# A change to a kernel

A Trainium2 kernel in raw Bass. Each change is traced through the code before it is run; then its result is given, and at the end why.

## The inputs

From the reference program:

~~~python
D_MODEL = 1024
BATCH = 1
SEQ = 256
DEPTH = 2
HEAD_DIM = 64
ATT_WIDTH = D_MODEL // 2
ATT_HEADS = ATT_WIDTH // HEAD_DIM
SG_WIDTH = D_MODEL // 4
SG_GROUPS = 4
SG_GROUP_DIM = SG_WIDTH // SG_GROUPS
CONV_WIDTH = D_MODEL // 4
MIX_WIDTH = ATT_WIDTH + SG_WIDTH + CONV_WIDTH
Q_OFF = 0
K_OFF = Q_OFF + ATT_WIDTH
V_OFF = K_OFF + ATT_WIDTH
SGU_OFF = V_OFF + ATT_WIDTH
SGV_OFF = SGU_OFF + SG_WIDTH
CA_OFF = SGV_OFF + SG_WIDTH
CG_OFF = CA_OFF + CONV_WIDTH
IN_COLS = CG_OFF + CONV_WIDTH
MOBA_BLOCK = 256
MOBA_TOPK = 3
Q_CHUNK = 128
SG_CHUNK = 128
CONV_TAPS = 31
ROPE_THETA = 10000.0
N_EXPERTS = 16
N_EXPERT_GROUPS = 4
EXPERTS_PER_GROUP = N_EXPERTS // N_EXPERT_GROUPS
TOP_K = 2
D_EXPERT = D_MODEL // 2
LN_EPS = 1e-5
NEG = -1e30
DEEPNORM_ALPHA = (2.0 * DEPTH) ** 0.25
DEEPNORM_BETA = (8.0 * DEPTH) ** -0.25
kernel_name = "hymba_moba_gmlp_conformer_grouped_moe"
_drawn_inputs = setup_inputs
def setup_inputs(seed: int = 0) -> dict:
    key = jax.random.key(seed)
    ks = jax.random.split(key, 24)
    f32 = jnp.float32
    nrm = lambda k, shape, sc: jax.random.normal(k, shape, f32) * sc
    gain = lambda k, shape: 1.0 + 0.02 * jax.random.normal(k, shape, f32)
    return {
        "x": jax.random.normal(ks[0], (BATCH, SEQ, D_MODEL), f32),
        "ln_in_g": gain(ks[1], (D_MODEL,)),
        "ln_in_b": nrm(ks[2], (D_MODEL,), 0.02),
        "w_in": nrm(ks[3], (DEPTH, D_MODEL, IN_COLS), D_MODEL ** -0.5),
        "w_out": nrm(ks[4], (DEPTH, MIX_WIDTH, D_MODEL), MIX_WIDTH ** -0.5 * DEEPNORM_BETA),
        "sg_ln_g": gain(ks[5], (DEPTH, SG_WIDTH)),
        "sg_ln_b": nrm(ks[6], (DEPTH, SG_WIDTH), 0.02),
        "sg_w": nrm(ks[7], (DEPTH, SG_GROUPS, SG_CHUNK, SG_CHUNK), SG_CHUNK ** -0.5),
        "sg_b": gain(ks[8], (DEPTH, SG_GROUPS, SG_CHUNK)),
        "conv_w": nrm(ks[9], (DEPTH, CONV_TAPS, CONV_WIDTH), CONV_TAPS ** -0.5),
        "conv_b": nrm(ks[10], (DEPTH, CONV_WIDTH), 0.02),
        "conv_ln_g": gain(ks[11], (DEPTH, CONV_WIDTH)),
        "conv_ln_b": nrm(ks[12], (DEPTH, CONV_WIDTH), 0.02),
        "ln_mix_g": gain(ks[13], (DEPTH, D_MODEL)),
        "ln_mix_b": nrm(ks[14], (DEPTH, D_MODEL), 0.02),
        "w_router": nrm(ks[15], (D_MODEL, N_EXPERTS), D_MODEL ** -0.5),
        "router_bias": nrm(ks[16], (N_EXPERTS,), 0.01),
        "w_gate": nrm(ks[17], (DEPTH, N_EXPERTS, D_MODEL, D_EXPERT), D_MODEL ** -0.5),
        "w_up": nrm(ks[18], (DEPTH, N_EXPERTS, D_MODEL, D_EXPERT), D_MODEL ** -0.5),
        "w_down": nrm(ks[19], (DEPTH, N_EXPERTS, D_EXPERT, D_MODEL), D_EXPERT ** -0.5 * DEEPNORM_BETA),
        "ln_ffn_g": gain(ks[20], (DEPTH, D_MODEL)),
        "ln_ffn_b": nrm(ks[21], (DEPTH, D_MODEL), 0.02),
    }
def setup_inputs(seed=0):
    import zlib
    import numpy as np
    out = dict(_drawn_inputs(seed))
    spreads = {}
    factors = {'sg_ln_g': 14.596,
     'sg_ln_b': 17.202,
     'sg_b': 4.627,
     'conv_b': 3.012,
     'conv_ln_g': 4.413,
     'conv_ln_b': 8.0}
    for name, (base, spread) in spreads.items():
        noise = np.random.default_rng([zlib.crc32(name.encode()), seed]).standard_normal(out[name].shape)
        drawn = base * np.exp(spread * noise) if base else spread * noise
        out[name] = __import__('jax').numpy.asarray(drawn.astype(out[name].dtype))
    for name, factor in factors.items():
        out[name] = (out[name] * factor).astype(out[name].dtype)
    return out
~~~

## The kernel

This version passes the check below. Parts that the changes do not touch are left out, as marked.

~~~python
import math
from contextlib import ExitStack
import numpy as np
import concourse.bass as bass
from concourse import mybir
ALU = mybir.AluOpType
ACT = mybir.ActivationFunctionType
AX_X = mybir.AxisListType.X
F32 = mybir.dt.float32
BF16 = mybir.dt.bfloat16
I32 = mybir.dt.int32
F32R = mybir.dt.float32r
P = 128
SEQ = 256
TB = SEQ // P
D = 1024
KC = D // P
DEPTH = 2
HD = 64
HEADS = 8
ATT = HEADS * HD
SG = 256
GROUPS = 4
CV = 256
CB = CV // P
TAPS = 31
PAD = TAPS - 1
EXPERTS = 16
EGROUPS = 4
PER_GROUP = EXPERTS // EGROUPS
DE = 512
FC = DE // P
PAIRS = EXPERTS // 2
SLOTS = 64
ROUNDS = SEQ // SLOTS
EPS = 1e-5
NEG = -1e30
ALPHA = (2.0 * DEPTH) ** 0.25
SCALE = HD ** -0.5
BANK = 512
UNIT = 4096
RING = 8
SLABS = 5 + 2
PAIR_UNITS = 6
LAYER_UNITS = SLABS + PAIR_UNITS * PAIRS
SLAB_COLS = [2048, 0, 512, 1536, 1024]
BODY = 4
TURNS = BODY * PAIR_UNITS // RING
ITERS = PAIRS // BODY
assert BODY * PAIR_UNITS % RING == 0
KEEP_START, KEEP_NORM, KEEP_MIX, KEEP_ROUTER, KEEP_SLOTS = 18, 17, 4, 12, 8
TR_ACT, TR_DVE = TB + 3, TB + 1
T_COS, T_SIN, T_IOTA, T_TIE, T_ID, T_BEFORE, T_MASK = 0, 64, 128, 192, 208, 336, 464
T_COLS = T_MASK + 256
OUT_CHUNKS = [4, 5, 6, 7, 0, 1, 2, 3]
SPLITS = 4
LN_TILES = 4 * TB
COL_NORMS = 2 * DEPTH
def constants():
    t = np.zeros((P, T_COLS), np.float32)
    half = HD // 2
    inv = (10000.0 ** (-np.arange(half, dtype=np.float64) / half)).astype(np.float32)
    ang = np.arange(SEQ, dtype=np.float32)[:, None] * inv[None, :]
    for b in range(TB):
        t[:, T_COS + b * half:T_COS + (b + 1) * half] = np.cos(ang[b * P:(b + 1) * P].astype(np.float64))
        t[:, T_SIN + b * half:T_SIN + (b + 1) * half] = np.sin(ang[b * P:(b + 1) * P].astype(np.float64))
    t[:, T_IOTA:T_IOTA + SLOTS] = 1 + np.arange(SLOTS)
    t[:, T_TIE:T_TIE + 16] = (np.arange(4)[None, :] < np.arange(4)[:, None]).reshape(-1)
    r = np.arange(P)
    t[:, T_ID:T_ID + P] = r[:, None] == r[None, :]
    t[:, T_BEFORE:T_BEFORE + P] = r[:, None] < r[None, :]
    t[:, T_MASK + P:T_MASK + 2 * P] = np.where(r[None, :] > r[:, None], np.float32(NEG), np.float32(0))
    return t
def trunk(nc, x, ln_in_g, ln_in_b, w_in, w_out, sg_ln_g, sg_ln_b, sg_w, sg_b, conv_w, conv_b,
          conv_ln_g, conv_ln_b, ln_mix_g, ln_mix_b, w_router, router_bias, w_gate, w_up, w_down,
          ln_ffn_g, ln_ffn_b, table, out):
    with ExitStack() as ctx:
        def sb(name, shape, dt=F32):
            return ctx.enter_context(nc.sbuf_tensor(name, [P] + shape, dt))
        def sem(name):
            return ctx.enter_context(nc.semaphore(name))
        bank = [ctx.enter_context(nc.psum_tensor(f"bank{i}", [P, BANK], F32)) for i in range(8)]
        ring = sb("ring", [RING, UNIT])
        h = sb("h", [TB, D])
        xT = sb("xT", [KC, SEQ])
        xT_at = nc.sbuf_base - 4 * KC * SEQ
        mix = sb("mix", [TB, D])
        normal = mix
        acc = mix
        area_a = sb("area_a", [3072])
        area_a_at = nc.sbuf_base - 4 * 3072
        area_b = sb("area_b", [3072])
        area_b_at = nc.sbuf_base - 4 * 3072
        uv = sb("uv", [TB, 2 * SG])
        v_rows = mix[:, :, 0:ATT]
        glu = sb("glu", [CB, PAD + SEQ])
        conv = mix[:, 0, 0:CB * SEQ].rearrange("p (c t) -> p c t", c=CB)
        ln_par = sb("ln_par", [2, D])
        col_par = sb("col_par", [COL_NORMS, 2, KC])
        sg_ln = sb("sg_ln", [DEPTH, 2, SG])
        cv_ln = sb("cv_ln", [DEPTH, 2, CV])
        sgwT = sb("sgwT", [DEPTH, GROUPS, P])
        sgbT = sb("sgbT", [DEPTH * GROUPS])
        tapsT = sb("tapsT", [CB, DEPTH * TAPS + DEPTH])
        w_rt = sb("w_rt", [KC, EXPERTS])
        r_bias = sb("r_bias", [EXPERTS])
        tab = sb("tab", [T_BEFORE])
        before_bf = sb("before_bf", [P], BF16)
# ... lines 109 to 140 left out
        back = [area_b[:, 1024 + 256 * i:1280 + 256 * i].rearrange("p (b t) -> p b t", b=TB) for i in range(2)]
        pick = area_b[:, 1536:1792].rearrange("p (b s) -> p b s", b=TB)
        pick_w = area_b[:, 1792:2048].rearrange("p (b s) -> p b s", b=TB)
        sgw_rows = area_a[:, 0:1024].rearrange("p (n s) -> p n s", n=DEPTH * GROUPS)
        taps_rows = area_a[0:DEPTH * TAPS + DEPTH, 1024:1280]
        sgb_rows = area_a[0:DEPTH * GROUPS, 1280:1408]
        orders = area_b[:, 0:3 * P]
# ... lines 148 to 152 left out
        w_split = [nc.alloc_sbuf_tensor_at(f"w_split{i}", [P, 2, BANK], F32R,
                                           offset=area_a_at + i * 4096 if i < 3 else area_b_at + 8192)
                   for i in range(SPLITS)]
        ident = tab[:, T_ID:T_ID + P]
# ... lines 157 to 219 left out
        class Pass:
            def __init__(self, name, used_sem, landed_sems, unit0, used0, pair0, rounds):
                self.unit0 = unit0
                self.load0 = unit0 if rounds == 1 and name == "main" else 0
                self.used0 = used0
                self.pair0 = pair0
                self.rounds = rounds
                self.used = used_sem
                self.landed = landed_sems
        def moe_sems(name):
            return {k: sem(f"{name}_{k}") for k in (
                "pick", "gathered", "pick_t", "xe", "back", "silu", "hid", "hid_t", "hidT", "down_half", "y", "comb", "added", "renumber")}
        main_sems = moe_sems("moe")
        passes = []
# ... lines 234 to 241 left out
        def unit_at(n):
            return ring[:, n % RING, :]
        def wait_unit(pe, n):
            pe.wait_ge(landed[n % RING], 16 * (n // RING + 1))
        def bcast_row(ap1d, n):
            return ap1d.rearrange("(a n) -> a n", a=1).to_broadcast([P, n])
        block = ctx.enter_context(nc.Block())
        @block.sync
        def _(sp):
# ... lines 251 to 258 left out
            def load_setup():
                sp.dma_start(ln_par[:, 0, :], bcast_row(ln_in_g, D)).then_inc(par_in, 16)
                sp.dma_start(ln_par[:, 1, :], bcast_row(ln_in_b, D)).then_inc(par_in, 16)
                sp.dma_start(taps_rows[0:DEPTH * TAPS, :], conv_w.rearrange("l k c -> (l k) c")).then_inc(setup_in, 16)
                sp.dma_start(taps_rows[DEPTH * TAPS:, :], conv_b).then_inc(setup_in, 16)
                sp.dma_start(sgb_rows, sg_b.rearrange("l g t -> (l g) t")).then_inc(setup_in, 16)
                sp.dma_start(sgw_rows, sg_w.rearrange("l g t s -> t (l g) s")).then_inc(setup_in, 16)
            def load_small():
                sp.dma_start(orders, table[:, T_BEFORE:T_COLS]).then_inc(small_in, 16)
                sp.dma_start(w_rt[:, :, :], w_router.rearrange("(p c) n -> p c n", c=KC)).then_inc(small_in, 16)
                sp.dma_start(r_bias[:, :], bcast_row(router_bias, EXPERTS)).then_inc(small_in, 16)
                for dst, g, s in ((sg_ln, sg_ln_g, sg_ln_b), (cv_ln, conv_ln_g, conv_ln_b)):
                    for i, src in enumerate((g, s)):
                        sp.dma_start(dst[:, :, i, :],
                                     src.rearrange("(a l) n -> a l n", a=1).to_broadcast([P, DEPTH, SG]))\
                          .then_inc(small_in, 16)
            def load_slab(l, i, n):
# ... lines 276 to 278 left out
                if i < 5:
                    src = w_in[l].rearrange("(p c) n -> p c n", c=KC)[:, :, SLAB_COLS[i]:SLAB_COLS[i] + BANK]
                else:
                    src = w_out[l].rearrange("(c p) n -> p c n", p=P)[:, :, (i - 5) * BANK:(i - 4) * BANK]
                if n == 0:
                    sp.dma_start(dst[:, :, CV:], src[:, :, CV:]).then_inc(first_half_in, 16)
                    sp.dma_start(dst[:, :, 0:CV], src[:, :, 0:CV]).then_inc(landed[0], 16)
                else:
                    sp.dma_start(dst, src).then_inc(landed[n % RING], 16)
            def load_pairs(l, ps, rnd, it):
                for j in range(BODY):
                    first = it * (2 * BODY) + 2 * j
                    for u in range(PAIR_UNITS):
                        k = PAIR_UNITS * j + u
                        turn = rnd * (ITERS * BODY * PAIR_UNITS) + it * (BODY * PAIR_UNITS)
                        sp.wait_ge(ps.used, turn + (ps.used0 + k - RING + 1))
                        half = u // 2 if u < 4 else u - 4
                        if u < 4:
                            w = (w_gate, w_up)[u % 2][l].rearrange("e (p c) n -> p e (c n)", c=KC)
                        else:
                            w = w_down[l].rearrange("e (p c) n -> p e (c n)", c=FC)
                        src = w[:, bass.ds(first, 2), half * 2048:(half + 1) * 2048]
# ... lines 301 to 303 left out
            for l in range(DEPTH):
                main, more = passes[l]
                for i in range(SLABS):
                    load_slab(l, i, l * LAYER_UNITS + i)
                    if l == 0 and i == 0:
                        load_setup()
                    if l == 0 and i == 1:
                        load_small()
                with sp.Fori(0, ITERS) as it:
# ... lines 313 to 327 left out
        def _(pe):
# ... lines 329 to 333 left out
                    pe.transpose(bank[3][:, cb * nt:(cb + 1) * nt], taps_rows[:, cb * P:(cb + 1) * P],
                                 ident[0:nt, 0:nt])
                pe.transpose(bank[3][:, 256:256 + DEPTH * GROUPS], sgb_rows,
                             ident[0:DEPTH * GROUPS, 0:DEPTH * GROUPS]).then_inc(setup_pe, 1)
                for n in range(DEPTH * GROUPS):
                    mm = pe.transpose(bank[6 + n // 4][:, (n % 4) * P:(n % 4 + 1) * P], sgw_rows[:, n, :], ident)
                    if n % 4 == 3:
                        mm.then_inc(setup_pe, 1)
            def keep_clock(at, n):
                for _ in range(n):
                    pe.matmul(bank[at][:, :], ones_bf[:, :], ones_bf[:, :].unsqueeze(1).to_broadcast([P, 4, P]),
                              start=True, stop=True)
            def turn(src, b):
                for half in range(2):
                    dst = bank[2 * b + half]
                    for c in range(4):
                        mm = pe.transpose(dst[:, c * P:(c + 1) * P], src[:, b, 4 * half + c::KC], ident)
                    mm.then_inc(tr_pe, 1)
            def wait_xT(l, stage, b):
                pe.wait_ge(tr_act, TR_ACT * l + (b + 1 if stage == 0 else TB + 2 + b))
                pe.wait_ge(tr_dve, TR_DVE * l + (b + 1 if stage == 0 else TB + b))
            def block_slab(n, b, dst):
                wait_unit(pe, n)
                w = unit_at(n).rearrange("p (c n) -> p c n", c=KC)
                for c in range(KC):
                    mm = pe.matmul(dst[:, :], xT[:, c, b * P:(b + 1) * P], w[:, c, :],
                                   start=c == 0, stop=c == KC - 1)
                if b == TB - 1:
                    mm.then_inc(used, 1)
                return mm
            def product(l, i, b):
                n, k0 = i // KC, i % KC
                if k0 % 4 == 0:
                    pe.wait_ge(x_lo_ready, 2 * TB * l + TB * (k0 // 4) + b + 1)
                pe.wait_ge(w_lo_ready, 2 * KC * l + i + 1)
                w = w_split[i % SPLITS]
                for k, (x, part) in enumerate(((x_hi, 0), (x_hi, 1), (x_lo, 0))):
                    mm = pe.matmul(bank[4 + 2 * b + n][:, :], x[:, k0, b * P:(b + 1) * P], w[:, part, :],
                                   start=k0 == 0 and k == 0, stop=k0 == KC - 1 and k == 2)
                    if k0 == KC - 1 and b == 0 and k == 0:
                        mm.then_inc(used, 1)
                if b == TB - 1:
                    mm.then_inc(chunk_used, 1)
                return mm
            def rows_slab(n, banks):
                for b in range(TB):
                    block_slab(n, b, bank[banks[b]])
            def experts(l, ps, rnd, it):
                s = ps.s
                pairs_before = rnd * PAIRS + it * BODY
                def nth(name, j, k=1, per=1):
                    pe.wait_ge(s[name], pairs_before * per + ((ps.pair0 + j) * per + k))
                def landed_unit(k):
                    at = (ps.unit0 + k) % RING
                    turns = rnd * (ITERS * TURNS * 16) + it * (TURNS * 16)
                    pe.wait_ge(ps.landed[at], turns + 16 * ((ps.load0 + k) // RING + 1))
                    return ring[:, at, :]
                def gather(j):
                    nth("pick", j, 1, 2)
                    for c in range(KC):
                        for b in range(TB):
                            mm = pe.matmul(bank[c // 4][:, (c % 4) * P:(c % 4 + 1) * P], h[:, b, c::KC],
                                           pick[:, b, :], start=b == 0, stop=b == TB - 1)
                        if c % 4 == 3:
                            mm.then_inc(s["gathered"], 1)
                    nth("pick", j, 2, 2)
                    if j >= 2:
                        nth("added", j - 2, 3, 4)
                    elif j == 1:
                        nth("back", 0)
                    for b in range(TB):
                        mm = pe.transpose(bank[7][:, b * P:(b + 1) * P], pick_w[:, b, :], ident)
                    mm.then_inc(s["pick_t"], 1)
                def gate_up(j):
                    for u in range(4):
                        if u % 2 == 0:
                            nth("xe", j, u // 2 + 1, 2)
                        w = landed_unit(PAIR_UNITS * j + u).rearrange("p (e c n) -> p e c n", e=2, c=4)
                        for c in range(4):
                            for e in range(2):
                                k = 4 * (u // 2) + c
                                mm = pe.matmul(bank[2 + u % 2][e * SLOTS:(e + 1) * SLOTS, :],
                                               xe[:, k, e * SLOTS:(e + 1) * SLOTS], w[:, e, c, :],
                                               start=k == 0, stop=k == KC - 1)
                        mm.then_inc(ps.used, 1)
                def turn_hid(j):
                    nth("hid", j)
                    for c in range(FC):
                        mm = pe.transpose(bank[2][:, c * P:(c + 1) * P], hid[:, c::FC], ident)
                    mm.then_inc(s["hid_t"], 1)
                def down(j):
                    nth("hidT", j)
                    for u in range(2):
                        w = landed_unit(PAIR_UNITS * j + 4 + u).rearrange("p (e c n) -> p e c n", e=2, c=2)
                        for n in range(2):
                            for c in range(2):
                                for e in range(2):
                                    k = 2 * u + c
                                    mm = pe.matmul(bank[5 + n][e * SLOTS:(e + 1) * SLOTS, :],
                                                   hidT[:, k, e * SLOTS:(e + 1) * SLOTS],
                                                   w[:, e, c, n * BANK:(n + 1) * BANK],
                                                   start=k == 0, stop=k == FC - 1)
                            if u == 1 and n == 0:
                                mm.then_inc(s["down_half"], 1)
                        mm.then_inc(ps.used, 1)
                def combine(j):
                    nth("back", min(j + 1, BODY - 1))
                    for k in range(4):
                        n, b = k // 2, k % 2
                        if b == 0:
                            nth("y", j, n + 1, 2)
                        if k == 1 and j:
                            nth("added", j - 1, 4, 4)
                        if k >= 2:
                            nth("added", j, k - 1, 4)
                        mm = pe.matmul(bank[(7, 4)[k % 2]][:, :], back[j % 2][:, b, :],
                                       y[:, n * BANK:(n + 1) * BANK], start=True, stop=True)
                        mm.then_inc(s["comb"], 1)
                gather(0)
                for j in range(BODY):
                    gate_up(j)
                    if j:
                        combine(j - 1)
                    elif j < BODY - 1:
                        gather(j + 1)
                    turn_hid(j)
                    if j and j < BODY - 1:
                        gather(j + 1)
                    down(j)
                combine(BODY - 1)
                nth("added", BODY - 1, 4, 4)
            pe.wait_ge(pool_const, 3)
            keep_clock(5, KEEP_START)
            pe.wait_ge(table_in, 16)
            for l in range(DEPTH):
                u0 = l * LAYER_UNITS
                if l:
                    keep_clock(5, KEEP_NORM)
                for b in range(TB):
                    pe.wait_ge(norm_ready, 2 * TB * l + b + 1)
                    turn(normal, b)
                wait_xT(l, 0, TB - 1)
                w = unit_at(u0).rearrange("p (c n) -> p c n", c=KC)
                for k in (2, 3, 0, 1):
                    if l == 0 and k == 2:
                        pe.wait_ge(first_half_in, 16)
                    elif k == (2, 0)[l == 0]:
                        wait_unit(pe, u0)
                    for c in range(KC):
                        mm = pe.matmul(bank[4 + k // 2][:, (k % 2) * SEQ:(k % 2 + 1) * SEQ],
                                       w[:, c, k * P:(k + 1) * P], xT[:, c, :], start=c == 0, stop=c == KC - 1)
                mm.then_inc(used, 1)
                if l == 0:
                    setup()
                rows_slab(u0 + 1, (0, 1))
                if l == 0:
                    pe.wait_ge(setup_copied, 1)
                rows_slab(u0 + 2, (2, 3))
                pe.wait_ge(conv_step, CB * TAPS * (l + 1))
                for b in range(TB):
                    for cb in range(CB):
                        mm = pe.transpose(bank[4][:, b * CV + cb * P:b * CV + (cb + 1) * P],
                                          conv[:, cb, b * P:(b + 1) * P], ident)
                mm.then_inc(convT_pe, 1)
                rows_slab(u0 + 3, (6, 7))
                pe.wait_ge(rot_done, 2 * TB * (l + 1))
                for b in range(TB):
                    for i in range(2):
                        for hp in range(HEADS // 2):
                            mm = pe.transpose(bank[2 * i + b][:, hp * P:(hp + 1) * P],
                                              qk_rows[:, b, i * ATT + hp * P:i * ATT + (hp + 1) * P], ident)
                        mm.then_inc(qkT_pe, 1)
                pe.wait_ge(conv_ln_done, TB * (l + 1))
                block_slab(u0 + 4, 0, bank[4]).then_inc(v0_pe, 1)
                pe.wait_ge(gelu_ready, TB * (l + 1))
                pe.wait_ge(qkT_act, 2 * l + 1)
                pe.wait_ge(qkT_dve, 2 * l + 1)
                for par in range(2):
                    pe.matmul(bank[6 + par][:, :], ident_bf[:, :],
                              mask_bf[:, P:2 * P].unsqueeze(1).to_broadcast([P, 4, P]), start=True, stop=False,
                              skip_group_check=True)
                for hp in range(HEADS // 2):
                    for par in range(2):
                        q = slice(par * HD, (par + 1) * HD)
                        mm = pe.matmul(bank[6 + par][:, hp * P:(hp + 1) * P], qkT[q, 0, hp, 0:P], qkT[q, 1, hp, 0:P],
# ... lines 519 to 543 left out
                for g in range(6):
                    pe.wait_ge(prob_ready, 3 * l + g // 2 + 1)
                    for i in range(4):
                        src = prob0[:, 4 * g + i, :] if g < 2 else prob1[:, 2 * g - 4 + i // 2, (i % 2) * P:(i % 2 + 1) * P]
                        mm = pe.transpose(bank[(g + 6) % 8][:, i * P:(i + 1) * P], src, ident)
                    mm.then_inc(probT_pe, 1)
# ... lines 550 to 583 left out
                for b in range(TB):
                    pe.wait_ge(norm_ready, 2 * TB * l + TB + b + 1)
                    turn(normal, b)
                    if b == 0:
                        keep_clock(5, KEEP_MIX)
                if l == 0:
                    pe.wait_ge(small_in, 16 * 7)
# ... lines 591 to 595 left out
                mm.then_inc(router_pe, 1)
                keep_clock(7, KEEP_ROUTER)
                pe.wait_ge(mask_ready, l + 1)
                pe.wait_ge(casts, 3)
# ... lines 600 to 603 left out
                pe.matmul(bank[5][:, 32:48], ones_bf[:, :], mask_row[:, 1, :], start=False, stop=True)\
                  .then_inc(before_pe, 1)
                keep_clock(7, KEEP_SLOTS)
                main, more = passes[l]
                pe.wait_ge(h_ready, 2 * TB * (l + 1))
# ... lines 609 to 617 left out
        def _(act):
            def next_params(gain, shift, free_after):
                act.wait_ge(h_ready, free_after)
                act.dma_start(ln_par[:, 0, :], bcast_row(gain, D)).then_inc(par_in, 16)
                act.dma_start(ln_par[:, 1, :], bcast_row(shift, D)).then_inc(par_in, 16)
            def scaled_columns(stage, norm, parts):
                for b, half in parts:
                    act.wait_ge(tr_pe, 4 * stage + 2 * b + half + 1)
                    for i in range(4):
                        c = 4 * half + i
                        ins = act.activation(xT[:, c, b * P:(b + 1) * P], bank[2 * b + half][:, i * P:(i + 1) * P],
                                             ACT.Identity, scale=col_par[:, norm, 0, c:c + 1],
                                             bias=col_par[:, norm, 1, c:c + 1])
                    ins.then_inc(tr_act, 1)
            def w_high(l, i):
                n = l * LAYER_UNITS + 5 + i // KC
                if i % KC == 0:
                    act.wait_ge(landed[n % RING], 16 * (n // RING + 1))
                if i >= SPLITS:
                    act.wait_ge(chunk_used, 2 * KC * l + i - SPLITS + 1)
                c = OUT_CHUNKS[i % KC]
                act.activation(w_split[i % SPLITS][:, 0, :], unit_at(n)[:, c * BANK:(c + 1) * BANK], ACT.Copy)\
                   .then_inc(w_hi_ready, 1)
            def x_high(l):
                for half in range(2):
                    for b in range(TB):
                        act.wait_ge(tr_pe, 4 * (3 * l + 1) + TB * half + b + 1)
                        act.activation(x_hi[:, 4 * half:4 * half + 4, b * P:(b + 1) * P],
                                       bank[(5 + 2 * b, b)[half]][:, :].rearrange("p (c t) -> p c t", c=4), ACT.Copy)\
                           .then_inc(x_hi_ready, 1)
            def experts(l, ps, rnd, it):
                s = ps.s
                pairs_before = rnd * PAIRS + it * BODY
                units_before = pairs_before * PAIR_UNITS
                def nth(name, j, k=1, per=1):
                    act.wait_ge(s[name], pairs_before * per + ((ps.pair0 + j) * per + k))
                def tokens(j):
                    for half in range(2):
                        nth("gathered", j, half + 1, 2)
                        act.activation(xe[:, 4 * half:4 * half + 4, :],
                                       bank[half][:, :].rearrange("p (c s) -> p c s", c=4), ACT.Copy)\
                           .then_inc(s["xe"], 1)
                    nth("pick_t", j)
                    act.activation(back[j % 2], bank[7][:, 0:SEQ].rearrange("p (b t) -> p b t", b=TB), ACT.Copy)\
                       .then_inc(s["back"], 1)
                tokens(0)
                for j in range(BODY):
                    act.wait_ge(ps.used, units_before + (ps.used0 + PAIR_UNITS * j + 4))
                    act.activation(silu, bank[2][:, :], ACT.Silu).then_inc(s["silu"], 1)
                    if j < BODY - 1:
                        tokens(j + 1)
                    for n in range(2):
                        if n == 0:
                            nth("down_half", j)
                        else:
                            act.wait_ge(ps.used, units_before + (ps.used0 + PAIR_UNITS * (j + 1)))
                        act.activation(y[:, n * BANK:(n + 1) * BANK], bank[5 + n][:, :], ACT.Copy)\
# ... lines 675 to 677 left out
            for l in range(DEPTH):
# ... lines 679 to 694 left out
                for qb in range(TB):
                    act.wait_ge(max_ready, TB * l + qb + 1)
                    for hd in range(HEADS):
                        if qb == 0:
                            src, dst = bank[6 + hd % 2][:, (hd // 2) * P:(hd // 2 + 1) * P], prob0[:, hd, :]
                        else:
                            src = bank[2 * (hd // 4) + hd % 2][:, (hd // 2 % 2) * SEQ:(hd // 2 % 2 + 1) * SEQ]
                            dst = prob1[:, hd, :]
# ... lines 703 to 733 left out
            def inverse_deviations(n):
                for _ in range(n):
                    i = norms[0]
                    norms[0] += 1
                    pool.wait_ge(ln_var, i + 1)
                    pool.tensor_tensor(rstd[:, i:i + 1], var_eps[:, i:i + 1], half_neg[:, :], ALU.pow)\
                        .then_inc(ln_rstd, 1)
# ... lines 741 to 749 left out
            def gain_and_shift(b, first):
                pool.wait_ge(norm_ready, first + b + 1)
                pool.wait_ge(par_in, 32 * (first // TB + 1))
                pool.tensor_tensor(h[:, b, :], normal[:, b, :], ln_par[:, 0, :], ALU.mult).then_inc(gain_step, 1)
                products[0] += 1
                pool.wait_ge(gain_step, products[0])
                pool.tensor_tensor(h[:, b, :], h[:, b, :], ln_par[:, 1, :], ALU.add).then_inc(h_ready, 1)
            def rotate(l, i):
                for b in range(TB):
                    pool.wait_ge(rot_products, 2 * TB * l + 2 * i + b + 1)
                    a = by_cos[b].rearrange("p (h x d) -> p h x d", h=HEADS, x=2)
                    s = by_sin[b].rearrange("p (h x d) -> p h x d", h=HEADS, x=2)
                    o = qk_rows[:, b, i * ATT:(i + 1) * ATT].rearrange("p (h x d) -> p h x d", h=HEADS, x=2)
                    pool.tensor_tensor(o[:, :, 0, :], a[:, :, 0, :], s[:, :, 1, :], ALU.subtract)
                    pool.tensor_tensor(o[:, :, 1, :], a[:, :, 1, :], s[:, :, 0, :], ALU.add).then_inc(rot_done, 1)
# ... lines 765 to 780 left out
        def _(dve):
            steps = [0]
            def step(ins):
                steps[0] += 1
                ins.then_inc(dve_step, 1)
                dve.wait_ge(dve_step, steps[0])
            norms = [0]
            def norm_stats(src, b, width):
                parts = max(1, width // BANK)
                w = width // parts
                for k in range(parts):
                    ins = dve.bn_stats(stats[:, b, k, :], src[:, k * w:(k + 1) * w])
                step(ins)
                return norm_variance(b, parts)
            def norm_variance(b, parts):
                i = norms[0]
                norms[0] += 1
                step(dve.bn_aggr(mv[:, b, :], stats[:, b, 0:parts, :]))
                dve.tensor_scalar(var_eps[:, i:i + 1], mv[:, b, 1:2], EPS, None, ALU.add).then_inc(ln_var, 1)
                return i
            def norm_apply(i, src, dst, b, gain, shift, signal):
                step(dve.scalar_tensor_tensor(out=dst, in0=src, scalar=mv[:, b, 0:1], in1=gain,
                                              op0=ALU.subtract, op1=ALU.mult))
                dve.wait_ge(ln_rstd, i + 1)
                dve.scalar_tensor_tensor(out=dst, in0=dst, scalar=rstd[:, i:i + 1], in1=shift,
                                         op0=ALU.mult, op1=ALU.add).then_inc(signal, 1)
            def norm_center(i, src, b):
                dve.wait_ge(ln_rstd, i + 1)
                dve.tensor_scalar(normal[:, b, :], src, mv[:, b, 0:1], rstd[:, i:i + 1], ALU.subtract, ALU.mult)\
                   .then_inc(norm_ready, 1)
            def layer_norms(src, dst, gain, shift, width, signal):
                i = [norm_stats(src(b), b, width) for b in range(TB)]
                for b in range(TB):
                    norm_apply(i[b], src(b), dst(b), b, gain, shift, signal)
            def scaled_columns(stage, norm, blocks=range(TB)):
                for b in blocks:
                    dve.wait_ge(tr_pe, 4 * stage + 2 * b + 2)
                    for c in range(4):
                        ins = dve.tensor_scalar(xT[:, 4 + c, b * P:(b + 1) * P], bank[2 * b + 1][:, c * P:(c + 1) * P],
                                                col_par[:, norm, 0, 4 + c:5 + c], col_par[:, norm, 1, 4 + c:5 + c],
                                                ALU.mult, ALU.add)
                    ins.then_inc(tr_dve, 1)
            def w_low(l, i):
                dve.wait_ge(w_hi_ready, 2 * KC * l + i + 1)
                w, c = w_split[i % SPLITS], OUT_CHUNKS[i % KC]
                dve.tensor_tensor(w[:, 1, :], unit_at(l * LAYER_UNITS + 5 + i // KC)[:, c * BANK:(c + 1) * BANK],
                                  w[:, 0, :].bitcast(F32), ALU.subtract).then_inc(w_lo_ready, 1)
            def x_low(l):
                for half in range(2):
                    dve.wait_ge(tr_pe, 4 * (3 * l + 1) + 3 + half)
                    for b in range(TB):
                        dve.wait_ge(x_hi_ready, 2 * TB * l + TB * half + b + 1)
                        dve.tensor_tensor(x_lo[:, 4 * half:4 * half + 4, b * P:(b + 1) * P],
                                          bank[(5 + 2 * b, b)[half]][:, :].rearrange("p (c t) -> p c t", c=4),
                                          x_hi[:, 4 * half:4 * half + 4, b * P:(b + 1) * P].bitcast(F32), ALU.subtract)\
                           .then_inc(x_lo_ready, 1)
            def over_sums(l, qb, h0, h1):
                dve.wait_ge(exp_done, 2 * HEADS * l + HEADS * qb + h1)
                step(dve.reciprocal(row_inv[:, qb, h0:h1], row_sum[:, qb, h0:h1]))
                e = (prob0, prob1)[qb][:, h0:h1, :]
                dve.tensor_tensor(e, e, row_inv[:, qb, h0:h1].unsqueeze(2).to_broadcast([P, h1 - h0, (qb + 1) * P]),
                                  ALU.mult).then_inc(prob_ready, 1)
            def residual(l, b, n):
                half = h[:, b, n * BANK:(n + 1) * BANK]
                step(dve.scalar_tensor_tensor(out=half, in0=half, scalar=ALPHA, in1=bank[4 + 2 * b + n][:, :],
                                              op0=ALU.mult, op1=ALU.add))
                return dve.bn_stats(stats[:, b, n, :], half)
            def rotary_products(l, i):
                for b in range(TB):
                    src = bank[2 * i + b][:, :].rearrange("p (h d) -> p h d", d=HD // 2)
                    if i == 1:
                        dve.wait_ge(rot_done, 2 * TB * l + b + 1)
                    for t0, dst in ((T_COS, by_cos[b]), (T_SIN, by_sin[b])):
                        angle = tab[:, t0 + b * 32:t0 + (b + 1) * 32].unsqueeze(1).to_broadcast([P, 16, 32])
                        ins = dve.tensor_tensor(dst.rearrange("p (h d) -> p h d", d=HD // 2), src, angle, ALU.mult)
                    ins.then_inc(rot_products, 1)
# ... lines 857 to 866 left out
                                       r_bias[:, :].unsqueeze(1).to_broadcast([P, TB, EXPERTS]), ALU.add))
                def ranks(v, n, m, dst):
                    them = v.rearrange("p (g j) -> p g j", j=m).unsqueeze(2).to_broadcast([P, n, m, m])
                    one = v.rearrange("p (g j) -> p g j", j=m).unsqueeze(3).to_broadcast([P, n, m, m])
                    c0 = cmp[:, 0, 0:n * m * m].rearrange("p (g i j) -> p g i j", i=m, j=m)
                    c1 = cmp[:, 1, 0:n * m * m].rearrange("p (g i j) -> p g i j", i=m, j=m)
                    dve.tensor_tensor(c0, them, one, ALU.is_gt)
                    step(dve.tensor_tensor(c1, them, one, ALU.is_equal))
                    step(dve.tensor_tensor(c1, c1, tie.unsqueeze(1).to_broadcast([P, n, m, m]), ALU.mult))
                    step(dve.tensor_tensor(c0, c0, c1, ALU.add))
                    step(dve.tensor_reduce(dst, c0, AX_X, ALU.add))
                ranks(bi, TB * EGROUPS, PER_GROUP, ra.rearrange("p (g j) -> p g j", j=PER_GROUP))
                dve.tensor_scalar(se, ra, 2.0, None, ALU.is_lt)
                step(dve.scalar_tensor_tensor(out=ex, in0=ra, scalar=2.0, in1=bi, op0=ALU.is_lt, op1=ALU.mult))
                step(dve.tensor_reduce(gsum[:, 0, :], ex.rearrange("p (g j) -> p g j", j=PER_GROUP), AX_X, ALU.add))
                ranks(gsum[:, 0, :], TB, EGROUPS, gsum[:, 1, :].rearrange("p (g j) -> p g j", j=EGROUPS))
                chosen = mask_row[:, :, :].rearrange("p b (g j) -> p (b g) j", j=PER_GROUP)
                dve.scalar_tensor_tensor(out=chosen, in0=gsum[:, 1, :].unsqueeze(2).to_broadcast([P, TB * EGROUPS, PER_GROUP]),
                                         scalar=1.0, in1=se.rearrange("p (g j) -> p g j", j=PER_GROUP),
                                         op0=ALU.is_lt, op1=ALU.mult).then_inc(mask_ready, 1)
                dve.wait_ge(mask_ready, l + 1)
                step(dve.tensor_tensor(ra, mask_row[:, :, :].rearrange("p b e -> p (b e)"), sc, ALU.mult))
                step(dve.tensor_reduce(wsum[:, 0, :], rank[:, :, :], AX_X, ALU.add))
                step(dve.reciprocal(wsum[:, 1, :], wsum[:, 0, :]))
                for b in range(TB):
                    dve.tensor_scalar(gate[:, :, b, :], rank[:, b, :].rearrange("p (i e) -> p i e", e=2),
                                      wsum[:, 1, b:b + 1], None, ALU.mult)
                dve.wait_ge(before_pe, l + 1)
                for b in range(TB):
                    dve.scalar_tensor_tensor(out=slot[:, :, b, :],
                                             in0=bank[5][:, b * 16:(b + 1) * 16].rearrange("p (i e) -> p i e", e=2), scalar=1.0,
                                             in1=mask_row[:, b, :].rearrange("p (i e) -> p i e", e=2),
                                             op0=ALU.add, op1=ALU.mult)
                dve.tensor_reduce(fullest[:, l:l + 1], bank[5][:, 32:48], AX_X, ALU.max).then_inc(routed, 1)
                dve.wait_ge(routed, l + 1)
            def experts(l, ps, rnd, it):
                s = ps.s
                pairs_before = rnd * PAIRS + it * BODY
                units_before = pairs_before * PAIR_UNITS
                def nth(name, j, k=1, per=1):
                    dve.wait_ge(s[name], pairs_before * per + ((ps.pair0 + j) * per + k))
                def picks(j):
                    if j:
                        nth("pick_t", j - 1)
                    elif ps.rounds > 1:
                        dve.wait_ge(s["renumber"], rnd + 1)
                    pair = it * BODY + j
                    nums = slot[:, bass.ds(pair, 1), :, :].rearrange("p i b e -> p (i b e)")
                    wts = gate[:, bass.ds(pair, 1), :, :].rearrange("p i b e -> p (i b e)")
                    p3 = pick.rearrange("p b (e s) -> p (b e) s", e=2)
                    w3 = pick_w.rearrange("p b (e s) -> p (b e) s", e=2)
                    dve.tensor_tensor(p3, iota.unsqueeze(1).to_broadcast([P, 4, SLOTS]),
                                      nums.unsqueeze(2).to_broadcast([P, 4, SLOTS]), ALU.is_equal)\
                       .then_inc(s["pick"], 1)
                    nth("pick", j, 1, 2)
                    dve.tensor_tensor(w3, p3, wts.unsqueeze(2).to_broadcast([P, 4, SLOTS]), ALU.mult)\
                       .then_inc(s["pick"], 1)
                def add_back(j):
                    for k in range(4):
                        n, b = k // 2, k % 2
                        nth("comb", j, k + 1, 4)
                        a = acc[:, b, n * BANK:(n + 1) * BANK]
                        dve.tensor_tensor(a, a, bank[(7, 4)[k % 2]][:, :], ALU.add).then_inc(s["added"], 1)
                picks(0)
                for j in range(BODY):
                    if j < BODY - 1:
                        picks(j + 1)
                    nth("silu", j)
                    dve.tensor_tensor(hid, silu, bank[3][:, :], ALU.mult).then_inc(s["hid"], 1)
                    if j:
                        add_back(j - 1)
                    nth("hid_t", j)
                    dve.tensor_copy(hidT, bank[2][:, :].rearrange("p (c s) -> p c s", c=FC)).then_inc(s["hidT"], 1)
                add_back(BODY - 1)
                nth("added", BODY - 1, 4, 4)
            x_norm = []
            for b in range(TB):
                dve.wait_ge(x_in[b], 16)
                x_norm.append(norm_stats(h[:, b, :], b, D))
            for b in range(TB):
                norm_center(x_norm[b], h[:, b, :], b)
            dve.wait_ge(col_par_in, 16 * 6)
            for l in range(DEPTH):
                scaled_columns(3 * l, 2 * l)
                if l == 0:
                    dve.wait_ge(setup_pe, DEPTH + 1)
                    nt = DEPTH * TAPS + DEPTH
                    dve.tensor_copy(tapsT[:, :, :], bank[3][:, 0:CB * nt].rearrange("p (c k) -> p c k", c=CB))
                    dve.tensor_copy(sgbT[:, :], bank[3][:, 256:256 + DEPTH * GROUPS])
                    for n in range(DEPTH):
                        ins = dve.tensor_copy(sgwT[:, n, :, :], bank[6 + n][:, :].rearrange("p (g t) -> p g t", g=GROUPS))
                    ins.then_inc(setup_copied, 1)
                    dve.wait_ge(setup_copied, 1)
                    dve.wait_ge(pool_const, 3)
                dve.wait_ge(sig_ready, l + 1)
                dve.tensor_tensor(glu[:, :, PAD:PAD + SEQ], bank[4][:, :].rearrange("p (c t) -> p c t", c=CB),
                                  conv_sig, ALU.mult).then_inc(glu_ready, 1)
                dve.wait_ge(glu_ready, l + 1)
                dve.wait_ge(h_ready, 2 * TB * l + TB)
                for k in range(TAPS):
                    for cb in range(CB):
                        n = CB * k + cb
                        tap = tapsT[:, cb, l * TAPS + k:l * TAPS + k + 1]
                        src = glu[:, cb, k:k + SEQ]
                        if k == 0:
                            ins = dve.tensor_scalar(conv[:, cb, :], src, tap,
                                                    tapsT[:, cb, DEPTH * TAPS + l:DEPTH * TAPS + l + 1], ALU.mult, ALU.add)
                        else:
                            dve.wait_ge(conv_step, CB * TAPS * l + n - 1)
                            ins = dve.scalar_tensor_tensor(out=conv[:, cb, :], in0=src, scalar=tap,
                                                           in1=conv[:, cb, :], op0=ALU.mult, op1=ALU.add)
                        ins.then_inc(conv_step, 1)
                if l == 0:
                    dve.wait_ge(small_in, 16 * 7)
                    dve.tensor_copy(before_bf[:, :], orders[:, 0:P]).then_inc(casts, 1)
                    dve.tensor_copy(ident_bf[:, :], ident).then_inc(casts, 1)
                    dve.tensor_copy(mask_bf[:, :], orders[:, P:3 * P]).then_inc(casts, 1)
                    dve.wait_ge(casts, 3)
                dve.wait_ge(used, l * LAYER_UNITS + 2)
                rotary_products(l, 0)
                dve.wait_ge(used, l * LAYER_UNITS + 3)
                rotary_products(l, 1)
                dve.wait_ge(convT_pe, l + 1)
                layer_norms(lambda b: bank[4][:, b * CV:(b + 1) * CV], lambda b: mix[:, b, ATT + SG:D],
                            cv_ln[:, l, 0, :], cv_ln[:, l, 1, :], CV, conv_ln_done)
                for b in range(TB):
                    dve.wait_ge(qkT_pe, 4 * l + 2 * b + 2)
                    dve.tensor_copy(qkT[:, 1, :, b * P:(b + 1) * P],
                                    bank[2 + b][:, :].rearrange("p (c t) -> p c t", c=4)).then_inc(qkT_dve, 1)
                dve.wait_ge(gelu_ready, TB * (l + 1))
                layer_norms(lambda b: uv[:, b, SG:2 * SG], lambda b: uv[:, b, SG:2 * SG],
                            sg_ln[:, l, 0, :], sg_ln[:, l, 1, :], SG, sgv_ready)
                for qb in range(TB):
                    for i in range((2, 4)[qb]):
                        dve.wait_ge(scores_pe, 6 * l + 2 * qb + i + 1)
                        if qb == 0:
                            src = bank[6 + i][:, :].rearrange("p (h k) -> p h k", h=4)
                            dst = row_max[:, 0, i::2]
                        else:
                            src = bank[i][:, :].rearrange("p (h k) -> p h k", h=2)
                            dst = row_max[:, 1, 4 * (i // 2) + i % 2:4 * (i // 2) + i % 2 + 3:2]
# ... lines 1008 to 1033 left out
                for b in range(TB):
                    if b == 0:
                        dve.wait_ge(proj_pe, l + 1)
                    else:
                        dve.wait_ge(chunk_used, 2 * KC * (l + 1))
                    step(residual(l, b, 1))
# ... lines 1040 to 1053 left out
                if l < DEPTH - 1:
                    norm = [norm_stats(acc[:, b, :], b, D) for b in range(TB)]
                    for b in range(TB):
                        norm_center(norm[b], acc[:, b, :], b)
                else:
                    dve.wait_ge(par_in, 32 * (2 * l + 3))
                    layer_norms(lambda b: acc[:, b, :], lambda b: h[:, b, :], ln_par[:, 0, :], ln_par[:, 1, :], D,
                                result_ready)
_ORDER = ["x", "ln_in_g", "ln_in_b", "w_in", "w_out", "sg_ln_g", "sg_ln_b", "sg_w", "sg_b", "conv_w", "conv_b",
          "conv_ln_g", "conv_ln_b", "ln_mix_g", "ln_mix_b", "w_router", "router_bias", "w_gate", "w_up", "w_down",
          "ln_ffn_g", "ln_ffn_b"]
def kernel(**inputs):
# ... lines 1066 to 1069 left out
    for name in _ORDER:
        a = np.ascontiguousarray(inputs[name])
        arrays[f"in_{name}"] = a
        args.append(nc.dram_tensor(f"in_{name}", a.shape, mybir.dt.from_np(a.dtype), kind="ExternalInput").ap())
    arrays["in_table"] = constants()
    args.append(nc.dram_tensor("in_table", (P, T_COLS), F32, kind="ExternalInput").ap())
    args.append(nc.dram_tensor("out_0", (1, SEQ, D), F32, kind="ExternalOutput").ap())
    trunk(nc, *args)
    r = run_bass_kernel_spmd(nc, [arrays], core_ids=[0])
    return r.results[0]["out_0"]
~~~

## The check

Each version is built for the chip and then run in the instruction-level simulator with its race detector on. The run must end, and the outputs must be finite and agree with the reference within bounds. A version can fail by a data race, a semaphore race, a deadlock, NaN or inf, wrong values, a read of memory that it has not written, or a refusal by the build. The simulator fills memory that was never written with NaN and refuses most reads of bytes that still belong to an earlier tile.

## Change 1, to the kernel above

~~~diff
--- before.py
+++ after.py
@@ -48,7 +48,7 @@
 TURNS = BODY * PAIR_UNITS // RING
 ITERS = PAIRS // BODY
 assert BODY * PAIR_UNITS % RING == 0
-KEEP_START, KEEP_NORM, KEEP_MIX, KEEP_ROUTER, KEEP_SLOTS = 18, 17, 4, 12, 8
+KEEP_START, KEEP_NORM, KEEP_MIX, KEEP_ROUTER, KEEP_SLOTS = 18, 17, 9, 12, 6
 TR_ACT, TR_DVE = TB + 3, TB + 1
 T_COS, T_SIN, T_IOTA, T_TIE, T_ID, T_BEFORE, T_MASK = 0, 64, 128, 192, 208, 336, 464
 T_COLS = T_MASK + 256
@@ -388,14 +388,17 @@
                     turns = rnd * (ITERS * TURNS * 16) + it * (TURNS * 16)
                     pe.wait_ge(ps.landed[at], turns + 16 * ((ps.load0 + k) // RING + 1))
                     return ring[:, at, :]
-                def gather(j):
-                    nth("pick", j, 1, 2)
-                    for c in range(KC):
+                def gather(j, halves=(0, 1)):
+                    if 0 in halves:
+                        nth("pick", j, 1, 2)
+                    for c in range(4 * halves[0], 4 * halves[-1] + 4):
                         for b in range(TB):
                             mm = pe.matmul(bank[c // 4][:, (c % 4) * P:(c % 4 + 1) * P], h[:, b, c::KC],
                                            pick[:, b, :], start=b == 0, stop=b == TB - 1)
                         if c % 4 == 3:
                             mm.then_inc(s["gathered"], 1)
+                    if 1 not in halves:
+                        return
                     nth("pick", j, 2, 2)
                     if j >= 2:
                         nth("added", j - 2, 3, 4)
@@ -407,6 +410,8 @@
                 def gate_up(j):
                     for u in range(4):
                         if u % 2 == 0:
+                            if j == 0 and u == 2:
+                                gather(0, (1,))
                             nth("xe", j, u // 2 + 1, 2)
                         w = landed_unit(PAIR_UNITS * j + u).rearrange("p (e c n) -> p e c n", e=2, c=4)
                         for c in range(4):
@@ -436,9 +441,9 @@
                             if u == 1 and n == 0:
                                 mm.then_inc(s["down_half"], 1)
                         mm.then_inc(ps.used, 1)
-                def combine(j):
+                def combine(j, parts=range(4)):
                     nth("back", min(j + 1, BODY - 1))
-                    for k in range(4):
+                    for k in parts:
                         n, b = k // 2, k % 2
                         if b == 0:
                             nth("y", j, n + 1, 2)
@@ -449,16 +454,22 @@
                         mm = pe.matmul(bank[(7, 4)[k % 2]][:, :], back[j % 2][:, b, :],
                                        y[:, n * BANK:(n + 1) * BANK], start=True, stop=True)
                         mm.then_inc(s["comb"], 1)
-                gather(0)
+                gather(0, (0,))
                 for j in range(BODY):
                     gate_up(j)
-                    if j:
+                    if j == 0:
+                        gather(1, (0,))
+                    elif j < BODY - 1:
                         combine(j - 1)
+                    else:
+                        combine(j - 1, (0, 1))
+                    turn_hid(j)
+                    if j == 0:
+                        gather(1, (1,))
                     elif j < BODY - 1:
                         gather(j + 1)
-                    turn_hid(j)
-                    if j and j < BODY - 1:
-                        gather(j + 1)
+                    else:
+                        combine(j - 1, (2, 3))
                     down(j)
                 combine(BODY - 1)
                 nth("added", BODY - 1, 4, 4)
@@ -921,8 +932,8 @@
                     nth("pick", j, 1, 2)
                     dve.tensor_tensor(w3, p3, wts.unsqueeze(2).to_broadcast([P, 4, SLOTS]), ALU.mult)\
                        .then_inc(s["pick"], 1)
-                def add_back(j):
-                    for k in range(4):
+                def add_back(j, parts=range(4)):
+                    for k in parts:
                         n, b = k // 2, k % 2
                         nth("comb", j, k + 1, 4)
                         a = acc[:, b, n * BANK:(n + 1) * BANK]
@@ -934,9 +945,11 @@
                     nth("silu", j)
                     dve.tensor_tensor(hid, silu, bank[3][:, :], ALU.mult).then_inc(s["hid"], 1)
                     if j:
-                        add_back(j - 1)
+                        add_back(j - 1, (0, 1) if j == BODY - 1 else range(4))
                     nth("hid_t", j)
                     dve.tensor_copy(hidT, bank[2][:, :].rearrange("p (c s) -> p c s", c=FC)).then_inc(s["hidT"], 1)
+                    if j == BODY - 1:
+                        add_back(j - 1, (2, 3))
                 add_back(BODY - 1)
                 nth("added", BODY - 1, 4, 4)
             x_norm = []
~~~

### Trace

1. The diff by hunk:
   - `KEEP_MIX` goes from 4 to 9 and `KEEP_SLOTS` from 8 to 6: repeat counts of dummy matmuls into banks 5 and 7.
   - `gather` takes `halves`: `pick`, `pick_w`, `h`, banks 0, 1, 7, semaphores `pick`, `gathered`, `pick_t`.
   - `gate_up(0)` issues `gather(0, (1,))` before unit 2.
   - `combine` takes `parts`: banks 7 and 4, `y`, `back`, semaphore `comb`.
   - The PE body loop is reordered: `gather(1)` is split around `turn_hid(0)`, and `combine(2)` around `turn_hid(3)`.
   - `add_back` takes `parts`. At j=3 the DVE does parts 0 and 1 before `hid_t`, and parts 2 and 3 after writing `hidT`.

2. KEEP counts. `keep_clock` has no semaphore, and the diff alters only its trip count. The mix call follows `norm_ready` for block 0, and that norm consumes the residual, whose read of `bank[4 + 2 * b + n]` includes bank 5 for b=0. The slots call uses bank 7, which the first `pick_w` transpose overwrites later on the same PE. No semaphore value shifts.

3. `gather(0, (0,))`. `range(0, 4)` gives c=0..3 into bank 0 with one `gathered` increment, after `nth("pick", 0, 1, 2)`. `gather(0, (1,))` gives `range(4, 8)`, c=4..7 into bank 1, a second `gathered`, the wait on pick 2, transposes into bank 7 and `pick_t`. Totals per pair stay at 2 `gathered` and 1 `pick_t`.

4. Can `gate_up(0)` starve on `xe`? Unit 0 waits for xe 1, which ACT `tokens(0)` gives after gathered 1. Unit 2 waits for xe 2, needing gathered 2, which is now issued immediately ahead of that wait. There is no cycle. The open accumulations are in banks 2 and 3, while the inserted matmuls write banks 1 and 7, so no `start` clears their written-bits: the Trainium skill's PSUM page limits that clear to the output's own bank and quadrants.

5. Is `pick` overwritten before the late half reads it? DVE `picks(1)` first takes `nth("pick_t", 0)`, incremented after the inserted matmuls and transposes. The skill's TensorE page says matmuls complete in program order, so the increment covers both halves' reads. Closed.

6. `gather(1, (0,))` overwrites bank 0 after `gate_up(0)`; ACT's read of bank 0 is covered by the passed xe 1 wait. `gather(1, (1,))` overwrites bank 1, whose reader is covered by xe 2. Its pick 1 wait was taken in the first half on the same queue. Its bank 7 transposes follow `nth("back", 0)`, covering ACT's prior read. ACT `tokens(1)` rewrites `xe` only after `used` reaches the four units of pair 0.

7. Deadlock at j=0. PE reaches `turn_hid(0)`, needing hid(0). DVE needs pick_t(0) for `picks(1)` and then silu(0); ACT issues silu(0) after `used`+4, before `tokens(1)`. After hid_t(0), DVE writes `hidT`, PE issues the second half of gather 1, ACT finishes `tokens(1)`, and `down(0)` supplies `down_half`. It advances.

8. Middle trips. At j=1, PE runs `gate_up(1)`, `combine(0)`, `turn_hid(1)`, `gather(2)`, `down(1)`. The gather waits added(0, 3), the DVE read of bank 7 at k=2, before transposing there. At j=2 `gather(3)` waits added(1, 3). Then `combine(j)` at k=0 writes bank 7 only after `nth("back", ...)` covers ACT's read. So in these trips the bank 7 reuse between successive combines rests on the gather's `added` wait.

9. Last trip, progress. PE: `gate_up(3)`, combine(2) k=0,1, `turn_hid(3)`, combine(2) k=2,3, `down(3)`, `combine(3)`. DVE: hid(3), adds k=0,1 of pair 2, wait hid_t(3), `hidT`, adds k=2,3 of pair 2, then `add_back(3)`. Combine(2) k=2 waits added(2, 1) and k=3 waits added(2, 2), both incremented before DVE's hid_t wait. Every wait can be met. Banks 5 and 6 are rewritten by `down(3)` after k=2 has taken y(2, 2), so ACT's reads are covered.

10. Last trip, bank 7. Combine(2) k=2 writes bank 7, and DVE reads it in `add_back(2, (2, 3))`, its increment making added(2, 3). The next writer is combine(3) k=0. Is that write ordered after the read? Its waits are `nth("back", min(4, 3))`, already met since `tokens(3)`, and `nth("y", 3, 1, 2)`. The `if k == 1 and j` wait on added(2, 4) comes one matmul later, and `k >= 2` does not apply.

11. Transitive routes for that write. y(3, 1) comes from ACT after `down_half(3)`, which comes from PE `down(3)`. `down(3)` waits hidT(3), and DVE issues that copy ahead of the k=2 add. Before the diff the whole `add_back(2)` stood before `hidT`, so the hidT wait covered added(2, 3) and (2, 4), DVE being a strict FIFO per the skill. Moving parts 2 and 3 behind the `hidT` copy removes that cover. Combine(2) k=3 demands only added(2, 2), the k=1 read of bank 4. No `gather(4)` exists to supply the wait found in step 8. The ring's landed and used semaphores carry no DVE progress.

12. What overlaps: DVE reads `bank[7][:, :]`, 128 partitions by 512 fp32, while PE may write the same full bank. That is a write after read with no edge, and also TensorE-write against VectorE-read on one bank, which the skill's PSUM page calls a collision. Its timing may usually be benign, since `down(3)` is 16 matmuls long and one add is short, but elapsed time is not an order. Lines 675 to 677, the tail of ACT's y copy, are left out; the printed waits that gate that copy are PE signals only.

13. Bank 4: combine(3) k=1 waits added(2, 4), covering its previous read. The final `nth("added", 3, 4, 4)` covers the next body's bank 7 transposes. The `acc` adds remain on DVE, and repeated halves are separated by comb waits that follow `added` waits: add(3, k=0) on `acc[:, 0, 0:512]` follows add(2, k=0) through added(2, 1) and comb.

14. Weighing. Splits, counts and progress hold. The one fault is the unordered pair on bank 7: the add of pair 2 at k=2 against combine(3) at k=0, in each run of the body. With the race detector on, the forecast is a data race on that PSUM bank; values would probably still be right on a lucky schedule, so a detector that saw only actual overlap is the residual doubt.

Verdict before the run: it fails with a data race (chance of passing: 10 in 100).

### Result

The version failed with a data race.

~~~text
PsumBankConflict: PSUM bank conflict (core 0): PE WRITE(bank7) and the earlier DVE READ(bank7) both use PSUM bank 7, partitions 0-31, and nothing orders them: the earlier instruction is DVE instruction #233 and engine PE is only synchronized with DVE instructions through #232.
Prior Instruction I-4906 : DVE TensorTensor wait:S[moe_comb]>=R[DVE_tmp_4903] out=[dt.float32@mix_set+512:[[2048, 128], [1, 512]]] in=[dt.float32@mix_set+512:[[2048, 128], [1, 512]], dt.float32@bank7_set:[[512, 128], [1, 512]]] op=AluOpType.add  update:S[moe_added]++1
Current Instruction I-1690 :  PE Matmult wait:S[moe_y]>=R[PE_tmp_1559] out=[dt.float32@bank7_set:[[512, 128], [1, 512]]] in=[dt.float32@area_b_set:[[3072, 128], [1, 512]], dt.float32@area_b_set+1280:[[3072, 128], [1, 128]]] start_tensor_calc=True stop_tensor_calc=True tile_size=(128, 128) tile_position=(0, 0)  update:S[moe_comb]++1
~~~

## Trying a fix

Steps 10 and 11 found it. I-4906, DVE #233, adds into `mix` at +512, so k=2 of pair 2; I-1690 reads `back[1]` at +1280, so combine(3) k=0. PE knows DVE only through #232. That matmul must wait for added(2, 3).

~~~diff
--- before.py
+++ after.py
@@ -448,6 +448,6 @@
                         if b == 0:
                             nth("y", j, n + 1, 2)
-                        if k == 1 and j:
-                            nth("added", j - 1, 4, 4)
+                        if k < 2 and j:
+                            nth("added", j - 1, k + 3, 4)
                         if k >= 2:
                             nth("added", j, k - 1, 4)
~~~

For k=0 the patch waits added(j-1, 3), the last DVE read of bank 7; for k=1 it keeps added(j-1, 4) for bank 4. Pair 2's add needs only comb(2, 3), already issued by PE, so no cycle arises. For pairs 1 and 2 the gather took the same wait. No increment changes. The residual risk is another fault behind the first, perhaps through left-out lines; steps 5 to 9 and 13 find none. Chance of passing: 92 in 100.

The patched version passed the check.

The run confirms that the wait at k=0 removes this conflict with no deadlock in the simulator; the patched version was not run on a chip. It cures the fault. For pairs 1 and 2 the wait adds no order. The overlap of `combine(3)` k=0 with the add, which the wait forbids, is the fault itself; the add may still run beside `down(3)`. "needs only comb(2, 3)" omits the DVE queue: that add also stands behind `nth("hid_t", j)` and the `hidT` copy. PE issues `turn_hid(3)` before the new wait, so there is still no cycle.

## Why change 1 failed

The deciding rule is on the Trainium skill's PSUM page: TensorE and VectorE may not use one bank and quadrant at the same time. Overlap would raise an error on a chip; whether `down(3)` always leaves the add enough time was not run. Before the change, the place of the whole `add_back(2)` ahead of the `hidT` copy gave these lines their order.

The trace in hindsight. Steps 10 and 11 decided it.

Step 8 overstates one point: "the bank 7 reuse between successive combines rests on the gather's `added` wait". In the middle trips the whole `add_back(j - 1)` still precedes the `hidT` copy, so `down(j)`'s wait covers that reuse as well.

Step 14's doubt, whether the detector objects without actual overlap, is settled: the message rests on missing order. Step 12 named the left-out tail of ACT's y copy; the message shows that no order came from it, and the patched version passed without touching it.

To carry over. When part of a consumer's work moves behind the instruction whose semaphore another engine waits for, find every later access that relied on that wait: a write to what the moved work reads or writes, a read of what it writes, and in PSUM any access by another engine to the same bank and quadrant. Check that a wait at that access or earlier in its queue, directly or through another engine, still covers the moved work. A wait that comes after the access does not.
